# A change to a kernel

A Trainium2 kernel in raw Bass. Each change is traced through the code before it is run; then its result is given, and at the end why.

## The inputs

From the reference program:

~~~python
D_MODEL = 1024
BATCH = 1
SEQ = 512
DEPTH = 1
GRID_W = 64
CTX_LEN = 256
N_MOD = 6
DIFF_HEADS = 4
DIFF_DH = 64
DIFF_VD = 2 * DIFF_DH
ATTN_WIDTH = DIFF_HEADS * DIFF_VD
HY_WIDTH = D_MODEL - ATTN_WIDTH
HY_ORDER = 2
HY_DIRS = 2
HY_EMB_DIM = 33
HY_BANDS = (HY_EMB_DIM - 1) // 2
HY_FILTER_ORDER = 64
HY_DECAY_TARGET = 1e-2
HY_FAST_DECAY_PCT = 0.3
HY_SLOW_DECAY_PCT = 1.5
Q_COLS = DIFF_HEADS * 2 * DIFF_DH
K_COLS = Q_COLS
V_COLS = ATTN_WIDTH
HY_COLS = (HY_ORDER + 1) * HY_WIDTH
IN_COLS = Q_COLS + K_COLS + V_COLS + HY_COLS
MIX_WIDTH = ATTN_WIDTH + HY_WIDTH
D_FF = 2816
SHORT_CONV = 3
ROPE_BASE = 10000.0
QBLOCK = 128
EPS = 1e-6
F32 = jnp.float32
MEM_LEN = 256
MIX_WIDTH_2 = D_MODEL
HGRN_WIDTH = MIX_WIDTH_2 // 2
MLSTM_WIDTH = MIX_WIDTH_2 - HGRN_WIDTH
HGRN_HEADS = 4
HGRN_HEAD_DIM = HGRN_WIDTH // HGRN_HEADS
MLSTM_HEADS = 4
MLSTM_HEAD_DIM = MLSTM_WIDTH // MLSTM_HEADS
CONV_WIDTH = 5
XATTN_HEADS = 4
XATTN_HEAD_DIM = D_MODEL // XATTN_HEADS
CHUNK = 64
def setup_inputs(seed=0):
    out = dict(first_inputs(seed))
    for name, value in second_inputs(seed + 1).items():
        if name != "x":
            out[name + "_2"] = value
    return out
def setup_inputs(seed=0):
    import zlib
    import numpy as np
    out = dict(_drawn_inputs(seed))
    spreads = {}
    factors = {'norm_mix': 8.0,
     'norm_ffn': 8.0,
     'lam_q1': 8.0,
     'lam_k1': 8.0,
     'lam_q2': 3.715,
     'lam_k2': 24.747,
     'subln': 8.0,
     'hy_conv_b': 8.0,
     'hy_freq': 8.0,
     'hy_norm': 8.0,
     'ffn_conv_b': 8.0,
     'norm_xattn_2': 8.0,
     'norm_mem_2': 7.825,
     'hgrn_norm_2': 2.779,
     'mlstm_conv_b_2': 8.0,
     'mlstm_norm_2': 3.15,
     'norm_mlp_2': 6.518}
    for name, (base, spread) in spreads.items():
        noise = np.random.default_rng([zlib.crc32(name.encode()), seed]).standard_normal(out[name].shape)
        drawn = base * np.exp(spread * noise) if base else spread * noise
        out[name] = __import__('jax').numpy.asarray(drawn.astype(out[name].dtype))
    for name, factor in factors.items():
        out[name] = (out[name] * factor).astype(out[name].dtype)
    return out
~~~

## The kernel

This version passes the check below. Parts that the changes do not touch are left out, as marked.

~~~python
import math
from contextlib import ExitStack
import concourse.bass as bass
from concourse import mybir
import numpy as np
F32 = mybir.dt.float32
I32 = mybir.dt.int32
ALU = mybir.AluOpType
ACT = mybir.ActivationFunctionType
AX = mybir.AxisListType.X
P = 128
D = 1024
# ... lines 13 to 35 left out
PARAMS = [("norm_mix", 8), ("norm_ffn", 8), ("final_norm", 8), ("b_mod", 48), ("subln", 1),
          ("hy_conv_w", 36), ("hy_conv_b", 12), ("hy_skip", 8), ("hy_norm", 4),
          ("ffn_conv_w", 66), ("ffn_conv_b", 22), ("hy_b", 3), ("hy_freq", 1), ("cc", 16),
# ... lines 39 to 41 left out
PCOL = {}
NPAR = 0
for _n, _w in PARAMS:
    PCOL[_n] = (NPAR, NPAR + _w)
# ... lines 46 to 232 left out
def transform_tables():
    def turns(a, b, parts):
        return math.pi * (np.outer(a, b) % (2 * parts)) / parts
# ... lines 236 to 247 left out
def two_blocks(nc, io, out_dram):
    tables = {n: nc.inline_tensor(v, name="table_" + n).ap() for n, v in transform_tables().items()}
    jobs = job_plan()
    slabs, slab_list = slab_plan()
    norms = norm_plan()
    split_no = split_plan(slab_list)
    operand_no = operand_plan()
    NJ = len(jobs)
    gate_rows = nc.dram_tensor("gate_rows", (2, 64, L), F32).ap()
    x_rest = nc.dram_tensor("x_rest", (P, KD, L), F32).ap()
    with ExitStack() as ctx:
        def sb(name, shape, dt=F32):
            return ctx.enter_context(nc.sbuf_tensor(name, shape, dt))
        sems = {}
        def sem(name):
            if name not in sems:
                sems[name] = ctx.enter_context(nc.semaphore(name))
            return sems[name]
        R32 = mybir.dt.float32r
        W = sb("weight_slots", [P, 2, 4096])
        W_lo = nc.alloc_sbuf_tensor_at("weight_slots_lo", [P, 2, 4096], R32, offset=nc.sbuf_base - 4 * 2 * 4096)
        TILES = 84
        arena = sb("arena", [P, TILES, 512])
        arena_at = nc.sbuf_base - 4 * TILES * 512
# ... lines 272 to 277 stand in the diff
        mod = sb("mod", [P, 48, 2])
        gain_x = sb("gain_x", [P, KD])
        gain_c = sb("gain_c", [P, KD])
        gain_f = sb("gain_f", [P, KD])
        gain_mix2 = sb("gain_mix2", [P, KD])
        subln = sb("subln_scaled", [P, 1])
        lam = sb("lam", [P, 4])
        stat = sb("softmax_stats", [P, 2, 16])
        refs = sb("hgrn_refs", [P, 4, 16])
        eps = sb("eps", [P, 1])
        neg_taps = sb("neg_taps", [P, NT])
        pool_note = sb("pool_note", [P, 1])
        mod_note = sb("mod_note", [P, 1])
        rstd = sb("rstd", [P, 512])
        PS = [ctx.enter_context(nc.psum_tensor(f"bank{b}", [P, 512], F32)) for b in range(8)]
        def tiles(a, n):
            return arena[:, a:a + n, :]
        def parts(name, a, n):
            return nc.alloc_sbuf_tensor_at(name, [P, n, 512], R32, offset=arena_at + 4 * 512 * a)[:]
        def tile(a):
            return arena[:, a, :]
        def words(a, n):
            k = -(-n // 512)
            return arena[:, a:a + k, :].rearrange("p a b -> p (a b)")[:, 0:n]
        def pc(name, i=0, n=1):
            a = PCOL[name][0] + i
            return par[:, a:a + n]
# ... lines 305 to 322 left out
        w4 = words(46, 2048)
# ... lines 324 to 329 left out
        posT, w123 = tile(60), tile(61)
# ... lines 331 to 335 left out
        sin_u, sin_n = tile(70), tile(71)
        hT = [tile(72), tile(73), tile(74)]
# ... lines 338 to 396 left out
        hm_lo, hm_hi = (parts(n, a, 4).rearrange("p a c -> p (a c)").rearrange("p (k t) -> p k t", k=KD)
                        for n, a in (("hm_lo", 20), ("hm_hi", 24)))
        vmem = words(32, 2 * D).rearrange("p (t e) -> p t e", t=2)
        qx = tiles(36, 8)
        xk_rows = words(58, 2 * D).rearrange("p (t e) -> p t e", t=2)
        pT = tiles(44, 2)
        pbuf = [tile(46), tile(47)]
        ao_lo, ao_hi = parts("ao_lo", 24, 8), parts("ao_hi", 16, 8)
        sq_lo, sq_hi = parts("sq_lo", 16, MH), parts("sq_hi", 32, MH)
        relu = [tile(a) for a in range(58, 62)]
        rsq = [tile(80), tile(81)]
        psum_full = sem("psum_full")
        psum_free = [sem(f"psum_free{b}") for b in range(8)]
        w_landed = [sem("w_landed0"), sem("w_landed1")]
        sq_ready, sq_used, sq_added = sem("sq_ready"), sem("sq_used"), sem("sq_added")
        rstd_ready, normed = sem("rstd_ready"), sem("normed")
        def full(eng, name):
            eng.wait_ge(psum_full, jobs[name] + 1)
            return PS[jobs[name] % 8]
        def done(eng, name):
            eng.wait_ge(psum_full, jobs[name] + 1)
        def free(ins, name):
            ins.then_inc(psum_free[jobs[name] % 8], 1)
        def evicted(eng, name):
            eng.wait_ge(psum_free[jobs[name] % 8], jobs[name] // 8 + 1)
        def conditions(s):
            return 2 if s < 4 else 1
        def loaded(eng, name):
            eng.wait_ge(sem("ld_" + name), 16)
        w_hi, w_lo = sem("w_hi"), sem("w_lo")
        x_hi, x_lo = sem("x_hi"), sem("x_lo")
        def slab_halves(kind, n):
            words_ = FFH[n // 4] * 256 if kind == "down" else 4096
            s = slabs[kind, n][0] % 2
            return [(s, 0, words_ // 2), (s, words_ // 2, words_)]
        def landings(s):
            return 32 * sum(slab_list[t][:2] not in COLUMN_SLABS for t in range(s % 2, s + 1, 2))
        high_parts = {n: [parts(f"weights_hi_in2_{n}_{a}", a, 4) for a in homes] for n, homes in HIGH_HOMES.items()}
        def high_half(kind, n, i):
            if kind == "in2" and n in HIGH_HOMES:
                return high_parts[n][i].rearrange("p a c -> p (a c)")
            s, a, b = slab_halves(kind, n)[i]
            return high(kind, n)[:, a:b]
        def ring_columns(kind, n, m):
            s = slabs[kind, n][0] % 2
            w, lo, hi = (v.rearrange("p (k c) -> p k c", k=KD)[:, :, P * m:P * m + P]
                         for v in (W[:, s, :], W_lo[:, s, :], W_lo[:, 1 - s, :]))
            return w, hi, lo
        low_parts = {key: parts(f"weights_lo_{key[0]}_{key[1]}", a, 8).rearrange("p a c -> p (a c)") for key, a in LOW_TILES.items()}
        def low(kind, n):
            return low_parts[kind, n] if (kind, n) in LOW_TILES else W_lo[:, slabs[kind, n][0] % 2, :]
        def high(kind, n):
            if kind in W_hi_in:
                return W_hi_in[kind]
            return W_hi_in2[n % 2] if kind == "in2" else W_hi[:, slabs[kind, n][0] % 2, :]
        norm_acc = {"norm_ctx": 51, "norm_hy": 60, "norm_ffn": 80, "norm_mid": 80, "norm_mix2": 81, "norm_mem": 83, "norm_xa": 83, "norm_mlp": 83, "norm_fin": 83}
# ... lines 453 to 460 left out
        sq_count, c_ = [], {True: 0, False: 0}
        for name, k, n in sq_list:
            pooled = name in norm_acc
            if (0 if pooled else -1) < k < n - 1:
                c_[pooled] += 1
            sq_count.append(c_[pooled])
        def hgrn_steps():
            return [(hp, lev) for hp in range(2) for lev in [0] + LEVELS + [256, 512]]
        def far_buffers(lev):
            return [t[:, 0:1024] for t in ((Fc, Gc) if lev == 256 else (kf, kb))]
        def near_count(hp, lev):
            return len(LEVELS) * hp + LEVELS.index(lev) + 1
        def step_after(hp, lev):
            return None if lev in (0, 512) else (hp, 2 * lev)
        def step_last_job(hp, lev):
            return f"lv_{2 * hp + 1}_512_1" if lev == 512 else f"lv_{2 * hp + 1}_{lev}"
        block = ctx.enter_context(nc.Block())
        def rows(w, c0, n):
            return w[:, c0:c0 + n].rearrange("(k p) c -> p k c", p=P)
        @block.sync
        def _(sp):
            def load(dst, src, name):
                sp.dma_start(dst, src).then_inc(sem("ld_" + name), 16)
# ... lines 484 to 489 stand in the diff
                if s >= 2:
                    done(sp, slab_list[s - 2][2])
            def k8(s):
                return W[:, s % 2, :].rearrange("p (k c) -> p k c", k=KD)
            def put(s, dst, src):
                h = dst.shape[1] // 2
                for a, b in ((0, h), (h, dst.shape[1])):
                    sp.dma_start(dst[:, a:b], src[:, a:b]).then_inc(w_landed[s % 2], 16)
            def slab(kind, n, w, c0):
                s = slabs[kind, n][0]
                if slab_list[s - 2][:2] in LOW_TILES:
                    sp.wait_ge(w_lo, 2 * split_no[slab_list[s - 2][:2]] + 2)
                else:
# ... lines 503 to 509 stand in the diff
            load(Kdft, tables["dft_k"].rearrange("(t p) f -> p t f", p=P), "dft_k")
            slab("mod", 2, io["w_mod"], 1024)
            slab("mod", 3, io["w_mod"], 1536)
            load(lam_in, io["lam"].partition_broadcast(P).rearrange("p (a d) -> p a d", a=4), "lam")
            load(ctxT, io["ctxT"].rearrange("(k p) t -> p k t", p=P), "ctx")
            load(tiles(82, 2), io["rope"].rearrange("(a p) t -> p a t", p=P), "rope")
            slab("k", 0, io["w_in"], 512)
            slab("q", 0, io["w_in"], 0)
            slab("v", 0, io["w_in"], 1024)
            for n in range(2):
                slab("hy", n, io["w_in"], 1536 + 512 * n)
            for m in range(HC):
                done(sp, f"hy_{HC + m}")
                sp.dma_start(ring_columns("hy", 2, m)[0], rows(io["w_in"], 2560 + P * m, P)).then_inc(sem(f"ld_hy_columns{m}"), 16)
            for m in range(HC):
                done(sp, f"hy_{2 * HC + m}")
                sp.dma_start(ring_columns("mod", 8, m)[0], rows(io["w_mod"], 4096 + P * m, P)).then_inc(sem("ld_mod_columns"), 16)
            load(Zdft, tables["dft_z"].rearrange("(t p) f -> p t f", p=P), "dft_z")
            for n in range(9, 12):
                slab("mod", n, io["w_mod"], 512 * n)
            done(sp, f"wt_{HEADS - 1}_{NT - 1}_1")
            load(Bdft, tables["idft_y"].rearrange("(f p) t -> p f t", p=P), "idft")
            for n in range(2):
                slab("out", n, io["w_out"], 512 * n)
# ... lines 534 to 597 left out
            load(xb, x_rest, "x_back")
# ... lines 599 to 620 left out
        def _(pe):
# ... lines 622 to 631 left out
            def end(ins):
                ins.then_inc(psum_full, 1)
                nxt[0] += 1
# ... lines 635 to 681 left out
            def split_product(name, w, m, op, x2, width=L, order=range(KD)):
                ps = begin(name)
                c = slice(P * m, P * m + P)
# ... lines 685 to 711 left out
            def modulation(s):
# ... lines 713 to 720 left out
                for k in range(KD):
                    g = 32 * (k % 4)
                    ins = mm(ps[g:g + 32, :], silu[:, k, :], w[:, k, :], start=k < 4, stop=k >= KD - 4, tile_position=(0, g))
                end(ins)
            def modulation_columns(s):
                ps = begin(f"modc_{s}")
                if s in SUMMED_MODS:
                    pe.wait_ge(sem("mod_summed"), s - SUMMED_MODS[0] + 1)
                    for m in range(4):
                        ins = mm(ps[:, 2 * m:2 * m + 1], mod_acc[s % 2][:, P * m:P * m + P], ones[:, 0:1], start=True, stop=True)
                else:
                    if s == 0:
                        pe.wait_ge(sem("pick_ready"), 1)
                    evicted(pe, f"mod_{s}")
                    for m in range(4):
                        ins = mm(ps[:, 2 * m:2 * m + 2], mod_row[s % 2][:, P * m:P * m + P], pick[:], start=True, stop=True)
                end(ins)
            def input_squares(k0, k1):
                ps = open_bank("norm_x") if k1 < KD else begin("norm_x")
                for k in range(k0, k1):
                    i = sq_at["norm_x", k]
                    pe.wait_ge(sq_ready, i + 1)
                    ins = mm(ps[:], ones[:], sq[i % 2], start=k == 0, stop=k == KD - 1)
                    if k < KD - 1:
                        ins.then_inc(sq_used, 1)
                if k1 == KD:
                    end(ins)
            pe.wait_ge(sem("ones_ready"), 1)
# ... lines 749 to 759 stand in the diff
            pe.wait_ge(sem("sin_done"), 3)
            loaded(pe, "w4")
            for o in range(2):
                for t in range(NT):
                    if (o, t) == (1, 2):
# ... lines 765 to 772 stand in the diff
                modulation(2 * o + 1)
            loaded(pe, "dft_k")
            for n, (o, c, m) in enumerate(SPECTRA):
                pe.wait_ge(sem("filter_ready"), NT * (o + 1))
                src = (Psum_f if c == "re" else Diff_f)[o]
                f0 = (256 if c == "im" else 0) + P * m
                for parity in range(2):
                    ps = begin(f"K{'EO'[parity]}{c}_{o}_{m}")
                    for t in range(2):
                        ins = mm(ps[:], Kdft[:, 2 * parity + t, f0:f0 + P], src[:, 2 * parity + t, :], start=t == 0, stop=t == 1)
                    end(ins)
                if n == 0:
                    modulation_columns(2)
                    modulation_columns(3)
            norm_sum("norm_ctx", CTX)
            first_products("k", "hx1", (hx1_hi, hx1_lo))
            def token_product(name, t, op, hi, lo, w):
                ps = begin(name)
                c = slice(P * t, P * t + P)
                for k in range(KD):
                    operand(op, k)
                    ins = mm3(ps[:], hi[:, k, c], lo[:, k, c], w[0][:, k, :], w[1][:, k, :], k == 0, k == KD - 1)
                end(ins)
            w = split_slab("k", 0)
# ... lines 797 to 885 left out
            for o in range(2):
# ... lines 887 to 897 left out
                loaded(pe, "dft_z")
# ... lines 899 to 909 left out
                loaded(pe, "idft")
# ... lines 911 to 975 left out
            cols = [slice(P * m, P * m + P) for m in range(HC)]
# ... lines 977 to 1053 left out
            def projection(n, kind, m):
# ... lines 1055 to 1065 left out
                t = slice(P * m, P * m + P)
# ... lines 1067 to 1179 left out
            for n in range(XH * NT + 2):
# ... lines 1181 to 1192 left out
                for m, k0, k1 in XQ_PARTS.get(n, ()):
                    ps = begin(f"xq_{4 + m}") if k1 == KD else open_bank(f"xq_{4 + m}")
                    c = slice(P * m, P * m + P)
# ... lines 1196 to 1200 left out
                for m, k0, k1 in XO_PARTS.get(n, ()):
                    w = split_half("xo", 0)
                    ps = begin(f"out3a_{m}") if k1 == KD // 2 else open_bank(f"out3a_{m}")
                    c = slice(P * m, P * m + P)
# ... lines 1205 to 1237 left out
            def mlp_part(first, q):
                for n in range(4):
# ... lines 1240 to 1252 left out
                    for m, j in enumerate(js):
                        c = slice(P * m, P * m + P)
# ... lines 1255 to 1267 left out
        def _(act):
            A = nc.scalar.activation
            def copy(out, name, src):
                full(act, name)
                free(A(out, src, ACT.Copy), name)
            def log_exp_tables():
                act.preload_act_table_set("natural_log_exp_and_others")
            def split_w(kind, n, halves=(0, 1)):
# ... lines 1276 to 1279 left out
                for i in halves:
# ... lines 1281 to 1304 left out
                dst = tile(norm_acc[name]) if name in norm_acc and k == 0 else sq[i % 2]
                A(dst[:, 0:width], src, ACT.Square, **({} if scale is None else {"scale": scale})).then_inc(sq_ready, 1)
            def norm_squares(name, src, width=L, before=None):
                at = norm_names.index(name)
                if at and name in norm_acc:
                    done(act, norm_names[at - 1])
                for k in range(norms[name][1]):
                    if before:
                        before(k)
                    square_tile(name, k, src(k), width)
            def norm_factor(name, width=L, features=D):
                first = norms[name][0]
                ps = full(act, name)
                if first:
                    act.wait_ge(normed, first)
                free(A(rstd[:, 0:width], ps[:, 0:width], ACT.Ln, scale=1.0 / features, bias=eps[:]), name)
                evicted(act, name)
                A(rstd[:, 0:width], rstd[:, 0:width], ACT.Exp, scale=-0.5).then_inc(rstd_ready, 1)
            def norm_stat(name, src, width=L, features=D, before=None):
                norm_squares(name, src, width, before)
                norm_factor(name, width, features)
            loaded(act, "par")
            act.wait_ge(sem("ones_ready"), 1)
            act.wait_ge(sem("silu_zero"), 1)
# ... lines 1329 to 1335 stand in the diff
                    for k in range(4 * n, 4 * n + 4):
                        square_tile("norm_x", k, xin[:, k, :], L)
            def mod_rows_out(s):
                if s in (2, 3, 8, 9):
                    done(act, f"modc_{s - 2}")
                copy(mod_row[s % 2], f"mod_{s}", PS[jobs[f"mod_{s}"] % 8][:])
            log_exp_tables()
            loaded(act, "delta")
            loaded(act, "neg_taps")
            def decays(o):
                for i in range(8 * o, 8 * o + 8):
                    if i == 2:
                        norm_factor("norm_x")
                    t, d = i // 2 % 4, i % 2
                    if i >= 2:
                        evicted(act, f"h4_{(i - 2) // 8}_{(i - 2) // 2 % 4}_{d}")
                    A(dec[i % 2], delta[:, 512 * (2 * o + d):512 * (2 * o + d) + 512], ACT.Exp,
                      scale=neg_taps[:, t:t + 1]).then_inc(sem("dec_ready"), 1)
            def spectrum_out(o, c, m):
                dst = (Kre if c == "re" else Kim)[o]
                copy(dst[:, m, :], f"KE{c}_{o}_{m}", PS[jobs[f"KE{c}_{o}_{m}"] % 8][:])
            decays(0)
            for s in (0, 1):
                mod_rows_out(s)
# ... lines 1360 to 1375 left out
            loaded(act, "ctx")
# ... lines 1377 to 1383 left out
            def heads_out(c, n):
                for m in range(HEADS):
# ... lines 1386 to 1388 left out
                    free(A(raw[:, m, :], ps[:], ACT.Copy), f"{c}_{m}")
# ... lines 1390 to 1400 left out
            def hyena_mid(m):
                ps = full(act, f"hy_{m}")
                A(u[:, m, :], ps[:], ACT.Identity, scale=pc("hy_conv_w", 12 + m), bias=pc("hy_conv_b", m)).then_inc(sem("hy_mid"), 1)
# ... lines 1404 to 1482 left out
            def gelu_tiles(half, i, u_, following):
# ... lines 1484 to 1493 left out
                for n in (2 * u_, 2 * u_ + 1):
# ... lines 1495 to 1500 left out
                    def w(name, c):
                        a = PCOL[name][0] + c + t0 + n
                        return par[:, bass.ds(a + 4 * i, 1)] if dyn else par[:, a + 4 * i:a + 4 * i + 1]
# ... lines 1504 to 1529 left out
            for k in range(KD):
# ... lines 1531 to 1534 left out
                square_tile("norm_mix2", k, x[:, k, :], scale=pc("final_norm", k))
# ... lines 1536 to 1541 left out
            free(A(r_mid, ps[:], ACT.Ln, scale=1.0 / D, bias=eps[:]), "norm_mid")
# ... lines 1543 to 1553 left out
            A(zg, zg, ACT.Identity, bias=pc("gate_b"))
            for m in range(HC):
                evicted(act, f"hq_{m}")
                q = q2[:, 512 * m:512 * m + 512]
                A(q, q, ACT.Silu, bias=pc("b_in_2", m))
            log_exp_tables()
            steps = hgrn_steps()
            def own_keys(hp):
# ... lines 1562 to 1565 left out
                c = slice(1024 * hp, 1024 * hp + 1024)
                for dst, src in zip(AB[0], (kf, kb)):
                    A(dst, src[:, c], ACT.Exp).then_inc(sem("own_keys"), 1)
            for d, kind in enumerate(("ff", "fb")):
                for m in range(HC):
# ... lines 1571 to 1574 left out
                    A(zbuf[n % 2], ps[:], ACT.Identity, bias=pc("b_in_2", 4 + n)).then_inc(sem("z_ready"), 1)
                    A(ebuf[n % 2], ps[:], ACT.Abs, bias=pc("b_in_2", 4 + n)).then_inc(psum_free[jobs[f"{kind}_{m}"] % 8], 1)
# ... lines 1577 to 1587 left out
            def far_out(h):
# ... lines 1589 to 1595 left out
                free(A(s[:, :, 512:640], pv[:, 1], ACT.Copy), name)
                for g in range(2):
# ... lines 1598 to 1600 left out
                    free(A(sv[:, 2 * g:2 * g + 2, 256 * (1 - g):256 * (1 - g) + 256], ps[:].rearrange("p (j t) -> p j t", j=2),
# ... lines 1602 to 1643 left out
            def projection_out(n, kind, m):
                if kind in ("hi", "mv"):
                    return
                b = pc("b_in_2", 4 * COLUMNS[kind] + m)
                ps = full(act, f"{kind}_{m}")
                if kind in ("hg", "mo"):
                    if kind == "mo":
                        act.wait_ge(sem("conv_done"), HC + m + 1)
                    free(A(mix2[:, m + 4 * (kind == "mo"), :], ps[:], ACT.Identity, bias=b), f"{kind}_{m}")
                else:
                    raw_ = mk if kind == "mq" else mk_raw
                    free(A(raw_[:, m, :], ps[:], ACT.Identity, bias=b), f"{kind}_{m}")
                if kind in ("mq", "mk"):
# ... lines 1657 to 1660 left out
                    A(o[:, m, :], raw_[:, m, :], ACT.Identity, scale=pc("mlstm_conv_w_2", 16 + c0 + m),
                      bias=pc("mlstm_conv_b_2", c0 + m)).then_inc(sem("conv_mid"), 1)
# ... lines 1663 to 1725 left out
            free(A(acol[:, 0:256], ps[:, 0:256], ACT.Copy), "acol")
            evicted(act, "acol")
            A(acol[:, 256:512], acol[:, 0:256], ACT.Copy, scale=-1.0).then_inc(sem("acol_minus"), 1)
            def decay(h, d, c):
# ... lines 1730 to 1744 left out
                for n, j in enumerate(order):
                    b = slice(P * j, P * j + P)
# ... lines 1747 to 1753 left out
                if h == 0:
                    free(ins, name)
# ... lines 1756 to 1804 left out
            loaded(act, "mem")
# ... lines 1806 to 1861 left out
            def high_mlp(k):
                A(mlp_hi[:, k, :], xb[:, k, :], ACT.Copy, scale=pc("norm_mlp_2", k)).then_inc(x_hi, 1)
# ... lines 1864 to 1891 left out
        def _(dve):
            V = nc.vector
            links = [0]
            def link(ins):
                links[0] += 1
                ins.then_inc(sem("dve_step"), 1)
                dve.wait_ge(sem("dve_step"), links[0])
# ... lines 1899 to 1903 left out
                for k in range(n):
                    if before:
                        before(k)
                    V.scalar_tensor_tensor(dst(k), src(k), gain(k), rstd[:, 0:width], ALU.mult, ALU.mult).then_inc(normed, 1)
            def split_w(kind, n, halves=(0, 1)):
                no = split_no[kind, n]
                for i in halves:
                    s, a, b = slab_halves(kind, n)[i]
                    dve.wait_ge(w_hi, 2 * no + i + 1)
                    V.tensor_tensor(low(kind, n)[:, a:b], W[:, s, a:b], high_half(kind, n, i).bitcast(F32), ALU.subtract).then_inc(w_lo, 1)
            def split_columns(n, m):
                dve.wait_ge(sem("columns_hi"), HC * (n - RING) + m + 1)
                w, hi, lo = ring_columns("in2", n, m)
                V.tensor_tensor(lo, w, hi.bitcast(F32), ALU.subtract).then_inc(sem("columns_lo"), 1)
            def split_x(name, k, lo, value, hi, shift=None):
                dve.wait_ge(x_hi, operand_no[name, k] + 1)
                if shift is None:
                    ins = V.tensor_tensor(lo, value, hi.bitcast(F32), ALU.subtract)
                else:
                    ins = V.scalar_tensor_tensor(lo, value, shift, hi.bitcast(F32), ALU.add, ALU.subtract)
                return ins.then_inc(x_lo, 1)
            loaded(dve, "par")
            TWO_PI = 2 * math.pi
            c1 = float(np.float32(6.28125))
# ... lines 1928 to 1946 stand in the diff
                evicted(dve, f"KE{c}_{o}_{m}")
                ps = full(dve, name)
                if c == "re":
                    V.tensor_tensor(k[:, 2 + m, :], k[:, m, :], ps[:], ALU.subtract)
                else:
                    V.tensor_tensor(k[:, 2 + m, :], ps[:], k[:, m, :], ALU.subtract)
                free(V.tensor_tensor(k[:, m, :], k[:, m, :], ps[:], ALU.add), name)
            def mod_column(s):
                ps = full(dve, f"modc_{s}")
                n = 2 if s < 4 else 1
                b = pc("b_mod", 4 * s, 4).unsqueeze(2).to_broadcast([P, 4, n])
                free(V.tensor_tensor(mod[:, 4 * s:4 * s + 4, 0:n], ps[:, 0:8].rearrange("p (m c) -> p m c", c=2)[:, :, 0:n], b, ALU.add), f"modc_{s}")
            def mod_products(s, rows_):
                acc = mod_acc[s % 2]
                for k in rows_:
                    i = KD * (s - SUMMED_MODS[0]) + k
                    dve.wait_ge(sem(f"ld_mod_row{i % 4}"), 16 * (i // 4 + 1))
                    row = mod_ring[i % 4]
                    g = silu[:, k, 0:1]
                    if k == 0:
                        done(dve, f"modc_{s - 2}")
                        V.tensor_scalar(acc, row, g, None, ALU.mult).then_inc(sem("mod_added"), 1)
                    else:
                        dve.wait_ge(sem("mod_added"), i)
# ... lines 1971 to 1976 left out
            for n in range(3):
                sine_argument(n)
                if n == 0:
                    loaded(dve, "con")
                    V.tensor_reduce(pick[:], ident.rearrange("p (j r) -> p r j", r=32)[:, 0:2, :], AX, ALU.add).then_inc(sem("pick_ready"), 1)
            for o in range(2):
                for t in range(NT):
# ... lines 1984 to 1996 left out
                    link(V.tensor_tensor(pd, pf, hb, ALU.subtract))
# ... lines 1998 to 2001 left out
            loaded(dve, "lam")
# ... lines 2003 to 2010 left out
            link(V.scalar_tensor_tensor(gain_x[:], mod[:, 8:16, 0], 1.0, pc("norm_mix", 0, 8), ALU.add, ALU.mult))
            link(V.scalar_tensor_tensor(gain_c[:], mod[:, 8:16, 1], 1.0, pc("norm_mix", 0, 8), ALU.add, ALU.mult))
# ... lines 2013 to 2030 left out
            link(V.tensor_tensor(lam[:, 3:4], lam[:, 1:2], lam[:, 0:1], ALU.subtract))
            link(V.tensor_scalar(lam[:, 2:3], lam[:, 3:4], -LAM_INIT, None, ALU.add))
            link(V.tensor_scalar(subln[:], pc("subln"), 1.0 - LAM_INIT, None, ALU.mult))
            loaded(dve, "rope")
            split_w("q", 0)
            def rope(c, dst, n):
                for m in range(HEADS):
# ... lines 2038 to 2043 left out
                    free(V.tensor_tensor(b_, ps[:], sin, ALU.mult), f"{c}rot_{m}")
# ... lines 2045 to 2060 left out
            def hyena_taps(m):
                dve.wait_ge(sem("hy_mid"), m + 1)
                ps = full(dve, f"hy_{m}")
                w = [pc("hy_conv_w", 12 * i + m) for i in (0, 2)]
                link(V.scalar_tensor_tensor(u[:, m, 1:L], ps[:, 0:L - 1], w[0], u[:, m, 1:L], ALU.mult, ALU.add))
                free(V.scalar_tensor_tensor(u[:, m, 0:L - 1], ps[:, 1:L], w[1], u[:, m, 0:L - 1], ALU.mult, ALU.add), f"hy_{m}")
# ... lines 2067 to 2098 left out
            for n in range(HEADS * NT):
# ... lines 2100 to 2104 left out
                for columns_ in HY_SPLITS.get(n, ()):
                    dve.wait_ge(sem("hy_columns_hi"), HC * (columns_[0] - 1) + columns_[1] + 1)
                    w, hi, lo = ring_columns("hy", *columns_)
                    V.tensor_tensor(lo, w, hi.bitcast(F32), ALU.subtract).then_inc(sem("hy_columns_lo"), 1)
# ... lines 2109 to 2117 left out
            def fold(o, c):
# ... lines 2119 to 2123 left out
                V.tensor_tensor(folded[:, c, 1, :], z[:, 0:256], z[:, 511:255:-1], ALU.subtract).then_inc(sem("fold_done"), 1)
# ... lines 2125 to 2129 left out
            for o in range(2):
                if o:
                    done(dve, "y_0_3")
                for m in range(HC):
# ... lines 2134 to 2139 left out
                    free(V.tensor_tensor(Y[:, 4 + m, :], zr[:], Kim[o][:, m, :], ALU.mult), re)
                    zi = full(dve, im)
                    V.tensor_tensor(ta, zi[:], Kim[o][:, m, :], ALU.mult).then_inc(sem("spec"), 1)
                    free(V.tensor_tensor(tb, zi[:], Kre[o][:, m, :], ALU.mult), im)
                    if (o, m) == (0, 1):
                        head_norm(HEADS - 1)
                    if m == HC - 1:
                        dve.wait_ge(sem("spec"), 2 * (HC * o + m + 1))
                        V.tensor_tensor(Y[:, m, :], Y[:, m, :], ta, ALU.subtract).then_inc(sem("y_last"), 1)
# ... lines 2149 to 2154 left out
                for c in range(HC):
                    name = f"y_{o}_{c}"
                    ps = full(dve, name)
                    z, skip = u[:, c, :], pc("hy_skip", HC * o + c)
# ... lines 2159 to 2162 left out
                    free(V.tensor_tensor(left, left, ps[:, 256:512], ALU.subtract), name)
# ... lines 2164 to 2168 left out
            normalise("norm_hy", lambda k: u[:, k, :], lambda k: pc("hy_norm", k), lambda k: mix[:, 4 + k, :])
# ... lines 2170 to 2173 left out
            loaded(dve, "x2")
            for m in range(KD):
                ps = full(dve, f"out_{m}")
                free(V.scalar_tensor_tensor(x[:, m, :], ps[:], mod[:, 16 + m, 0:1], x[:, m, :], ALU.mult, ALU.add), f"out_{m}")
                if m % 4 == 0:
                    split_w(*(("out", 1) if m == 0 else ("up", 0)))
            link(V.scalar_tensor_tensor(gain_f[:], mod[:, 32:40, 0], 1.0, pc("norm_ffn", 0, 8), ALU.add, ALU.mult))
            V.tensor_tensor(gain_mix2[:], pc("final_norm", 0, KD), pc("norm_mix_2", 0, KD), ALU.mult).then_inc(sem("gain_mix2"), 1)
# ... lines 2182 to 2184 left out
            def gate_tiles(half, i, u_, following):
# ... lines 2186 to 2188 left out
                if following is None:
                    s, no = slabs["up", n0][0] + u_ + 1, split_no["up", n0] + u_ + 1
                    for e, (a_, b_) in enumerate(((0, 2048), (2048, 4096))):
                        dve.wait_ge(w_hi, 2 * no + e + 1 + 4 * i)
                        V.tensor_tensor(W_lo[:, s % 2, a_:b_], W[:, s % 2, a_:b_], W_hi[:, s % 2, a_:b_].bitcast(F32),
                                        ALU.subtract).then_inc(w_lo, 1)
                else:
                    split_w(*following)
                for n in (2 * u_, 2 * u_ + 1):
                    ja = j0 + 2 * n
                    jb = ja + 1
                    def w(c):
                        a_ = PCOL["ffn_conv_w"][0] + c + t0 + n
                        return par[:, bass.ds(a_ + 4 * i, 1)] if dyn else par[:, a_ + 4 * i:a_ + 4 * i + 1]
# ... lines 2203 to 2210 left out
                for n in (2 * u_, 2 * u_ + 1):
# ... lines 2212 to 2215 left out
                    V.tensor_tensor(lo, f, hi.bitcast(F32), ALU.subtract).then_inc(sem("ff_lo"), 1)
            def gained_low(k):
                dve.wait_ge(x_hi, operand_no["xg", k] + 1)
                V.scalar_tensor_tensor(xg_lo[k], x[:, k, :], gain_mix2[:, k:k + 1], xg_hi[:, k, :].bitcast(F32),
                                       ALU.mult, ALU.subtract).then_inc(x_lo, 1)
            def half_out(kind, half, gain, after):
                for m in range(KD):
# ... lines 2223 to 2227 left out
                    free(V.scalar_tensor_tensor(x[:, m, :], ps[:], g, x[:, m, :], ALU.mult, ALU.add), f"{kind}_{n}")
# ... lines 2229 to 2232 left out
                    if half and m == 1:
                        dve.wait_ge(sem("wgate_hi"), 1)
                        V.tensor_tensor(wgate_lo, wgate, wgate_hi.bitcast(F32), ALU.subtract).then_inc(sem("wgate_lo"), 1)
# ... lines 2236 to 2257 left out
            free(V.tensor_tensor(r_mix, r_mix, r_mid, ALU.mult), "norm_mix2")
# ... lines 2259 to 2266 left out
            for name, dst in [("gates", zg)] + [(f"hq_{m}", q2[:, 512 * m:512 * m + 512]) for m in range(HC)]:
                ps = full(dve, name)
                free(V.tensor_tensor(dst, ps[:], rstd[:], ALU.mult), name)
            dve.wait_ge(normed, sum(norms["norm_mix2"]))
            def own_keys(hp):
                c = slice(1024 * hp, 1024 * hp + 1024)
# ... lines 2273 to 2275 left out
                link(V.tensor_tensor(kf[:, c], Fc[:, c], kf[:, c], ALU.subtract))
# ... lines 2277 to 2279 left out
            for d, (lf, kk, C) in enumerate(((lff, kf, Fc), (lfb, kb, Gc))):
                for m in range(HC):
                    n = HC * d + m
                    c = slice(512 * m, 512 * m + 512)
                    dve.wait_ge(sem("z_ready"), n + 1)
                    dve.wait_ge(sem("fe"), 2 * n + 2)
                    link(V.scalar_tensor_tensor(lf[:, c], zbuf[n % 2], 0.0, ebuf[n % 2], ALU.min, ALU.subtract))
                    V.tensor_tensor(kk[:, c], lf[:, c], zbuf[n % 2], ALU.subtract)
                    ins = V.tensor_tensor_scan(C[:, c], reset, lf[:, c], 0.0, ALU.mult, ALU.add)
                    if d:
                        link(ins)
                        link(V.tensor_copy(refs[:, 1, NT * m:NT * m + NT], C[:, c].rearrange("p (j t) -> p j t", t=P)[:, :, P - 1]))
                        ins = V.tensor_tensor(C[:, c], C[:, c], lf[:, c], ALU.subtract)
# ... lines 2293 to 2297 left out
                    if n in MID_TILES:
                        for k in MID_TILES[n]:
                            V.scalar_tensor_tensor(x[:, k, :], x[:, k, :], pc("final_norm", k), r_mid, ALU.mult, ALU.mult).then_inc(normed, 1)
# ... lines 2301 to 2319 left out
            def exponents(hp, lev):
# ... lines 2321 to 2327 left out
                V.tensor_tensor(Al, ref(Fc, 0, hp, lev), Fl, ALU.subtract)
                V.tensor_tensor(Ar, Gr, ref(Gc, 1, hp, lev), ALU.subtract).then_inc(sem("EA_ready"), 1)
                V.tensor_tensor(Bl, ref(Gc, 1, hp, lev), Gl, ALU.subtract)
                V.tensor_tensor(Br, Fr, ref(Fc, 0, hp, lev), ALU.subtract).then_inc(sem("EB_ready"), 1)
# ... lines 2332 to 2343 left out
            def near_out(hp, lev):
                for e in range(2):
# ... lines 2346 to 2350 left out
                    if lev == 0:
                        if hp:
                            done(dve, f"ho_{h - 2}")
                        free(V.tensor_copy(o, d_), name)
                    else:
# ... lines 2356 to 2358 left out
                        free(V.copy_predicated(o, mk_, d_), name)
            groups = [[(hp, lev)] for hp in range(2) for lev in [0] + LEVELS]
            groups = groups[:8] + [[(0, 256), (0, 512)]] + groups[8:] + [[(1, 256), (1, 512)]]
            def projection_out(kind, m):
                if kind in ("hi", "mv"):
                    o, b = (Vh, hrow) if kind == "hi" else (Vm, mrow)
                    ps = full(dve, f"{kind}_{m}")
                    free(V.tensor_tensor(o[:, m, :], ps[:], b, ALU.add), f"{kind}_{m}")
            def convolution(kind, m):
                r_, o, c0 = (mk, mq, 0) if kind == "mq" else (mk_raw, mk, HC)
                w = [pc("mlstm_conv_w_2", 8 * i + c0 + m) for i in range(5)]
# ... lines 2370 to 2377 left out
            def head_normed(h):
                rstd_is(f"norm_ho_{h}")
                b = ho_buf[h % 2]
                V.scalar_tensor_tensor(b, b, pc("hgrn_norm_2", h), rstd[:], ALU.mult, ALU.mult).then_inc(normed, 1)
# ... lines 2382 to 2400 left out
            for n, kind in enumerate(PROJECTIONS):
                for m in range(HC):
                    if (n, m) == (0, 0):
                        loaded(dve, "masks")
                        link(V.tensor_copy(masks[:], masks_f))
                        loaded(dve, "bias_rows")
# ... lines 2407 to 2438 left out
            link(V.scalar_tensor_tensor(m_lf[0:64, :], m_lf[0:64, :], 0.0, m_e[0:64, :], ALU.min, ALU.subtract))
            one = ones[:, 0:1]
            done(dve, "lv_3_512_1")
            def scans(out, src, op):
                for d in range(2):
                    r = slice(32 * d, 32 * d + 32)
# ... lines 2445 to 2449 left out
            V.tensor_tensor(m_a[0:64, :], m_ig[0:64, :], m_F[0:64, :], ALU.subtract).then_inc(sem("gate_a"), 1)
# ... lines 2451 to 2460 left out
            def head_scores(h, d, c):
                if h:
                    done(dve, f"den_{h - 1}_{c}")
                for n, j in enumerate(range(NT) if d == 0 else range(NT - 1, -1, -1)):
# ... lines 2465 to 2475 left out
                    else:
                        if n == 0:
                            dve.wait_ge(sem("S_ready"), NT * (h + 1))
                        free(ins, f"g_{h}_{j}")
            def head_limit(h, d):
# ... lines 2481 to 2483 left out
                free(V.tensor_tensor(m_den[d], den[:], m_den[d], ALU.max), f"den_{h}_{'fb'[d]}")
            def head_sum(h, d):
# ... lines 2486 to 2488 left out
                free(V.tensor_tensor(m_t if d else m_h[h % 2], num[:], m_den[d], ALU.mult), f"num_{h}_{c}")
            def lstm_out(h):
                rstd_is(f"norm_mo_{h}")
                r_ = m_h[h % 2]
                link(V.scalar_tensor_tensor(r_, r_, pc("mlstm_norm_2", h), rstd[:], ALU.mult, ALU.mult))
# ... lines 2494 to 2534 left out
            def residual(kind, tiles_):
                for m in tiles_:
                    ps = full(dve, f"{kind}_{m}")
                    free(V.tensor_tensor(xb[:, m, :], ps[:], xb[:, m, :], ALU.add), f"{kind}_{m}")
            loaded(dve, "x_back")
# ... lines 2540 to 2542 left out
            normalise("norm_mem", lambda k: memT[:, k, :], lambda k: pc("norm_mem_2", k), lambda k: hm[:, k, :], MEM)
# ... lines 2544 to 2552 left out
            normalise("norm_xa", lambda k: xb[:, k, :], lambda k: pc("norm_xattn_2", k), lambda k: xq_in[:, k, :])
# ... lines 2554 to 2560 left out
            def heads_low(h):
                for e in range(2):
# ... lines 2563 to 2565 left out
                    free(V.tensor_tensor(ao_lo[:, k, :], ps[:], ao_hi[:, k, :].bitcast(F32), ALU.subtract), f"xo_{h}_{e}")
# ... lines 2567 to 2589 left out
            def low_mlp(ks):
                for k in ks:
                    evicted(dve, f"out3_{k}")
                    dve.wait_ge(x_hi, operand_no["mlp", k] + 1)
                    V.scalar_tensor_tensor(xn_lo[:, k, :], xb[:, k, :], pc("norm_mlp_2", k), mlp_hi[:, k, :].bitcast(F32),
                                           ALU.mult, ALU.subtract).then_inc(x_lo, 1)
# ... lines 2596 to 2608 left out
            def mlp_part(q, last):
                for n in range(4):
# ... lines 2611 to 2613 left out
                    if not (last and n == 3):
                        s = s0 + n + 1
                        for e, (a, b) in enumerate(((0, 2048), (2048, 4096))):
                            dve.wait_ge(w_hi, 2 * (w0 + n + 1) + e + 1 + 8 * q)
                            V.tensor_tensor(W_lo[:, s % 2, a:b], W[:, s % 2, a:b], W_hi[:, s % 2, a:b].bitcast(F32),
                                            ALU.subtract).then_inc(w_lo, 1)
                    if n < 2:
                        for m in range(4 * n, 4 * n + 4):
# ... lines 2622 to 2628 left out
                            V.tensor_tensor(sq_lo[:, m, :], rsq[m % 2], sq_hi[:, m, :].bitcast(F32), ALU.subtract).then_inc(sem("sq_lo"), 1)
# ... lines 2630 to 2641 left out
            normalise("norm_fin", lambda k: xb[:, k, :], lambda k: pc("norm_final_2", k), lambda k: hx[:, k, :])
        @block.gpsimd
        def _(pool):
# ... lines 2645 to 2647 left out
            def load(dst, src, name):
                pool.dma_start(dst, src).then_inc(sem("ld_" + name), 16)
# ... lines 2650 to 2667 left out
            def spectrum_sums(o):
                for m in range(HC - 1):
                    ta, tb = hyt[m % 2]
                    pool.wait_ge(sem("spec"), 2 * (HC * o + m + 1))
                    G.tensor_tensor(Y[:, m, :], Y[:, m, :], ta, ALU.subtract).then_inc(sem("y_added"), 1)
# ... lines 2673 to 2677 left out
            def split_half(kind, n, e):
                s, a, b = slab_halves(kind, n)[e]
                pool.wait_ge(w_hi, 2 * split_no[kind, n] + e + 1)
                G.tensor_tensor(W_lo[:, s, a:b], W[:, s, a:b], W_hi[:, s, a:b].bitcast(F32), ALU.subtract).then_inc(w_lo, 1)
# ... lines 2682 to 2684 left out
            load(x, io["xT"].rearrange("(k p) t -> p k t", p=P), "x2")
# ... lines 2686 to 2699 left out
            load(masks_f, io["masks"].rearrange("p (n t) -> p n t", t=P), "masks")
            done(pool, "fb_3")
            load(tiles(82, 2), io["bias_rows"].partition_broadcast(P).rearrange("p (a t) -> p a t", a=2), "bias_rows")
            done(pool, "ho_3")
            load(tri, io["tri"].rearrange("p (d t) -> p d t", d=2), "tri")
            loaded(pool, "tri")
# ... lines 2706 to 2717 left out
            load(memT, io["memT"].rearrange("(k p) t -> p k t", p=P), "mem")
# ... lines 2719 to 2724 left out
def shape_constants():
    f32 = np.float32
    con = np.zeros((P, NCON), f32)
    con[:, slice(*CCOL["ident"])] = np.eye(P)
# ... lines 2729 to 2732 left out
    con[:, slice(*CCOL["swap"])] = swap
# ... lines 2734 to 2736 left out
    con[:, slice(*CCOL["neg_t"])] = -times.reshape(NT, P).T
# ... lines 2738 to 2747 left out
    w = (f32(2.0 * math.pi) * np.arange(L, dtype=f32)[:, None] / f32(L)).astype(f32)
# ... lines 2749 to 2754 left out
    arg = 2 * math.pi * (np.outer(k, k) % (2 * L)) / (2 * L)
# ... lines 2756 to 2765 left out
def kernel(**inputs):
# ... lines 2767 to 2769 left out
    par = np.zeros((P, NPAR), np.float32)
    def put(name, cols, rows=P):
        lo, hi = PCOL[name]
        par[:rows, lo:hi] = cols
# ... lines 2774 to 2777 left out
    put("hy_b", np.stack([a["hy_b1"][0], a["hy_b2"][0], a["hy_b3"][0]], 1), 64)
    put("hy_freq", a["hy_freq"].reshape(64, 1), 64)
# ... lines 2780 to 2782 left out
    lo = PCOL["gate_b"][0]
    for g in range(4):
        par[32 * g:32 * g + 4, lo] = b_in[4608 + 4 * g:4612 + 4 * g]
    w123 = np.zeros((64, 192), np.float32)
    w123[:33, 0:64] = a["hy_w1"][0]
    w123[:, 64:128] = a["hy_w2"][0]
    w123[:, 128:192] = a["hy_w3"][0]
    arrays = {
        "params": par, "xT": a["x"][0].T, "ctxT": a["ctx"][0].T, "memT": a["mem_2"][0].T,
        "hy_w123": w123, "hy_w4": a["hy_w4"][0],
# ... lines 2793 to 2800 left out
    io = {n: nc.dram_tensor("in_" + n, v.shape, mybir.dt.from_np(v.dtype), kind="ExternalInput").ap() for n, v in arrays.items()}
# ... lines 2802 to 2805 left out
~~~

## The check

Each version is built for the chip and then run in the instruction-level simulator with its race detector on. The run must end, and the outputs must be finite and agree with the reference within bounds. A version can fail by a data race, a semaphore race, a deadlock, NaN or inf, wrong values, a read of memory that it has not written, or a refusal by the build. The simulator fills memory that was never written with NaN and refuses most reads of bytes that still belong to an earlier tile.

## Change 1, to the kernel above

~~~diff
--- before.py
+++ after.py
@@ -272,6 +272,7 @@
         par = sb("params", [P, NPAR])
         con = sb("consts", [P, NCON])
         ones = sb("ones", [P, P])
+        hy_par = sb("hy_par", [P, 4])
         silu = sb("silu_c", [P, KD, 32])
         masks = nc.alloc_sbuf_tensor_at("level_masks", [P, len(LEVELS), P], mybir.dt.uint8, offset=nc.sbuf_base - 4 * 32 * KD)
         pick = sb("pick_rows", [P, 2])
@@ -484,6 +485,10 @@
             load(par[:], io["params"], "par")
             load(tile(60)[0:33, :], io["pos"], "pos")
             load(w123[0:64, 0:192], io["hy_w123"], "w123")
+            hy_cols = io["params"][0:64, PCOL["hy_b"][0]:PCOL["hy_freq"][1]]
+            for e in range(2):
+                load(hy_par[64 * e:64 * e + 64, :], hy_cols, "hy_par")
+            load(w123[64:128, 0:192], io["hy_w123"], "w123")
             load(con[:], io["consts"], "con")
             load(neg_taps[:], tables["neg_taps"], "neg_taps")
             def slot_free(s):
@@ -503,7 +508,8 @@
                     slot_free(s)
                 put(s, k8(s), rows(w, c0, 512))
             load(xin, io["xT"].rearrange("(k p) t -> p k t", p=P), "x")
-            load(w4[0:64, :], io["hy_w4"], "w4")
+            for e in range(2):
+                load(w4[64 * e:64 * e + 64, :], io["hy_w4"], "w4")
             load(delta, io["delta"].partition_broadcast(P), "delta")
             slab("mod", 0, io["w_mod"], 0)
             slab("mod", 1, io["w_mod"], 512)
@@ -749,11 +755,18 @@
             loaded(pe, "pos")
             loaded(pe, "w123")
             ps = begin("h1")
-            end(mm(ps[0:64, :], w123[0:33, 0:64], posT[0:33, :].rearrange("p (i e) -> p e i", e=2), start=True, stop=True))
+            halves = [slice(64 * e, 64 * e + 64) for e in range(2)]
+            for e in range(2):
+                ins = mm(ps[halves[e], 0:256], w123[0:33, 0:64], posT[0:33, :].rearrange("p (i e) -> p e i", e=2)[:, e, :],
+                         start=True, stop=True, tile_position=(0, 64 * e))
+            end(ins)
             for n in (1, 2):
                 pe.wait_ge(sem("sin_done"), n)
                 ps = begin(f"h{n + 1}")
-                end(mm(ps[0:64, :], w123[0:64, 64 * n:64 * n + 64], hT[n - 1][0:64, :], start=True, stop=True))
+                for e in range(2):
+                    ins = mm(ps[halves[e], 0:256], w123[halves[e], 64 * n:64 * n + 64], hT[n - 1][halves[e], 0:256],
+                             start=True, stop=True, tile_position=(64 * e, 64 * e))
+                end(ins)
                 if n == 1:
                     input_squares(0, KD // 2)
             input_squares(KD // 2, KD)
@@ -765,8 +778,9 @@
                         modulation_columns(0)
                     for d in range(2):
                         ps = begin(f"h4_{o}_{t}_{d}")
-                        end(mm(ps[:], hT[2][0:64, P * t:P * t + P], w4[0:64, 512 * (2 * o + d):512 * (2 * o + d) + 512],
-                               start=True, stop=True))
+                        e = t // 2
+                        end(mm(ps[:], hT[2][halves[e], P * (t % 2):P * (t % 2) + P],
+                               w4[halves[e], 512 * (2 * o + d):512 * (2 * o + d) + 512], start=True, stop=True))
                 if o == 1:
                     modulation_columns(1)
                 modulation(2 * o)
@@ -1329,7 +1343,7 @@
             A(silu[:, :, 0:2], pc("cc", 0, 16).rearrange("p (k c) -> p k c", c=2), ACT.Silu).then_inc(sem("silu_ready"), 1)
             for n in range(3):
                 act.wait_ge(sem("sin_arg"), n + 1)
-                A(hT[n][0:64, :], sin_u[0:64, :], ACT.Sin).then_inc(sem("sin_done"), 1)
+                A(hT[n][:, 0:256], sin_u[:, 0:256], ACT.Sin).then_inc(sem("sin_done"), 1)
                 if n == 0:
                     loaded(act, "x")
                 if n < 2:
@@ -1928,19 +1942,19 @@
             c2 = float(np.float32(TWO_PI - c1))
             c3 = float(np.float32(TWO_PI - c1 - c2))
             MAGIC = 1.5 * 2.0 ** 23
-            a = PCOL["hy_b"][0]
-            fq = pc("hy_freq")[0:64]
+            fq = hy_par[:, 3:4]
+            loaded(dve, "hy_par")
             def sine_argument(n):
                 ps = full(dve, f"h{n + 1}")
-                free(V.tensor_scalar(sin_u[0:64, :], ps[0:64, :], par[0:64, a + n:a + n + 1], fq, ALU.add, ALU.mult), f"h{n + 1}")
+                free(V.tensor_scalar(sin_u[:, 0:256], ps[:, 0:256], hy_par[:, n:n + 1], fq, ALU.add, ALU.mult), f"h{n + 1}")
                 evicted(dve, f"h{n + 1}")
-                link(V.tensor_scalar(sin_n[0:64, :], sin_u[0:64, :], 1.0 / TWO_PI, None, ALU.mult))
-                link(V.tensor_scalar(sin_n[0:64, :], sin_n[0:64, :], MAGIC, None, ALU.add))
-                link(V.tensor_scalar(sin_n[0:64, :], sin_n[0:64, :], MAGIC, None, ALU.subtract))
+                link(V.tensor_scalar(sin_n[:, 0:256], sin_u[:, 0:256], 1.0 / TWO_PI, None, ALU.mult))
+                link(V.tensor_scalar(sin_n[:, 0:256], sin_n[:, 0:256], MAGIC, None, ALU.add))
+                link(V.tensor_scalar(sin_n[:, 0:256], sin_n[:, 0:256], MAGIC, None, ALU.subtract))
                 for c in (c1, c2, c3):
-                    link(V.scalar_tensor_tensor(sin_u[0:64, :], sin_n[0:64, :], -c, sin_u[0:64, :], ALU.mult, ALU.add))
+                    link(V.scalar_tensor_tensor(sin_u[:, 0:256], sin_n[:, 0:256], -c, sin_u[:, 0:256], ALU.mult, ALU.add))
                 pi = float(np.nextafter(np.float32(math.pi), np.float32(0)))
-                V.tensor_scalar(sin_u[0:64, :], sin_u[0:64, :], pi, -pi, ALU.min, ALU.max).then_inc(sem("sin_arg"), 1)
+                V.tensor_scalar(sin_u[:, 0:256], sin_u[:, 0:256], pi, -pi, ALU.min, ALU.max).then_inc(sem("sin_arg"), 1)
             def spectrum_pair(o, c, m):
                 name = f"KO{c}_{o}_{m}"
                 k = (Kre if c == "re" else Kim)[o]
~~~

### Trace

1. The hunks, in order.
- Allocation: `hy_par = sb("hy_par", [P, 4])`, 16 bytes per partition, placed before `silu`.
- SP, first: `hy_cols`, two loads named `"hy_par"`, and a second load named `"w123"` into partitions 64 to 127.
- SP, second: `w4` is loaded twice under one name, into partitions 0 to 63 and 64 to 127.
- PE `h1`, `h2`, `h3`: two matmuls each, into partition halves of one bank, 256 columns, with explicit `tile_position`.
- PE `h4`: the operands come from half `e = t // 2`, columns `P * (t % 2)`.
- ACT: the `Sin` covers `[:, 0:256]` on 128 partitions.
- DVE: `fq = hy_par[:, 3:4]`, `loaded(dve, "hy_par")`, and the sine reduction on `[:, 0:256]` with `hy_par[:, n:n + 1]`.

2. Allocation. Does the new tensor disturb `masks`, which is placed at `nc.sbuf_base - 4 * 32 * KD`? That expression points back over `silu`, P x KD x 32 words, and `silu` is still the allocation just before it. `hy_par` lies below both. Growth is 16 bytes per partition (alignment aside), so no space sum is needed. `hy_cols` spans `PCOL["hy_b"][0]` to `PCOL["hy_freq"][1]`; in `PARAMS`, `("hy_b", 3), ("hy_freq", 1)` are adjacent, so it is 4 columns wide. Source [64, 4] and destination [64, 4] agree. Columns 0 to 2 are biases and column 3 is the frequency, as `hy_par[:, n:n + 1]` and `hy_par[:, 3:4]` need.

3. Token order. `h1` half e takes `posT[...]` rearranged `"p (i e) -> p e i"` at e, so half 0 holds the 256 even positions and half 1 the odd ones. Before, the 512 columns were even then odd. For `h4`, t=0 reads half 0 columns 0:128, t=1 half 0 columns 128:256, t=2 half 1 columns 0:128, t=3 half 1 columns 128:256. Those match old columns 0:128, 128:256, 256:384 and 384:512. The spectrum's `Kdft[:, 2 * parity + t, ...]` keeps its meaning. Values are right if the bytes have landed.

4. PE operands. For `h1`, K is 33 on partitions 0 to 32, output partitions start at 0 and 64, and `tile_position` is (0, 0) and (0, 64): column matches output start. For `h2`, e=1 has both inputs on partitions 64 to 127 and output at 64, position (64, 64), matching. For `h4`, e=1 has both operands starting at 64 and the output at 0; no position is given there, so it rests on the start partitions. Stationary width 64 or 128 and moving width 256 or 512 fit one bank.

5. Do the two matmuls of `h2` collide in their bank? They sit in different row tiles, (0, 0) and (64, 64). The Trainium skill's PSUM page quotes AWS that different row tiles may not access one bank at once, but its measured TensorE collision is within one bank and one 32-partition quadrant. Here outputs occupy quadrants 0 and 1 against 2 and 3. The clearing by `start=True` also stops at the quadrants written, so neither half disturbs the other. Whether the check applies the stricter rule is not shown. This remains a minor doubt.

6. One completion mark per `h` job? `end(ins)` puts one increment on the second matmul. The skill's TensorE page states that MATMULs complete in program order, so the first half is complete too. The evicting read `ps[:, 0:256]` covers exactly the two written halves.

7. ACT and DVE ranges. `sin_u[:, 0:256]` is written on all 128 partitions before it is read, `sin_n` likewise, and `hT[n][:, 0:256]` is written before both halves are read. The chain `sin_arg` to `sin_done` is unchanged in count: 3 increments each. Operands start at partition 0 in SBUF, and the one PSUM input is `ps`. This closes.

8. Now the new loads. SP's helper is `sp.dma_start(dst, src).then_inc(sem("ld_" + name), 16)`, and the reader's is `eng.wait_ge(sem("ld_" + name), 16)`. For `hy_par`, trip e=0 adds 16 and trip e=1 adds 16: the total is 32. DVE executes `loaded(dve, "hy_par")`, which asks for 16. Does anything make the 16 mean both halves? Between the two issues SP has no wait. `load` takes no count, and `loaded` is not altered by the diff. So the wait can pass with one of two loads landed.

9. Could queue order rescue it, so that 16 means the first load? The skill's DMA page says completion is not FIFO per issuing engine, and that two DMAs in flight sharing a semaphore can fill the count from a mixture of their engines' increments. So the threshold of 16 can be met by increments of e=0, of e=1, or of both partly. Even with strict order the second half would be uncovered: `V.tensor_scalar(sin_u[:, 0:256], ps[:, 0:256], hy_par[:, n:n + 1], fq, ...)` reads partitions 64 to 127, whose writer is the e=1 DMA.

10. Does another wait cover that DMA? `loaded(dve, "par")` covers the params load only. `full(dve, "h1")` waits on PE, which waited on `pos` and `w123`. The `w123` wait is itself at 16 of 32, so it does not show that its second load, which is issued after both `hy_par` loads, has landed. Nothing printed orders the e=1 write with the read.

11. `w123`. Loads go to partitions 0 to 63 and 64 to 127, both on `ld_w123`, total 32; PE waits 16 once, before `h1`. With the two in flight together, different increments can meet it. `h1` reads partitions 0 to 32, from the first load; `h2` with e=1 reads `w123[64:128, 64:128]`, from the second, after only `sin_done` 1. No wait for 32 stands in the printed lines.

12. `w4`. The same: two loads, total 32, `loaded(pe, "w4")` at 16, then `h4` for t=2 reads `w4[64:128, ...]`. This is a third instance.

13. Contrast with code that does share a semaphore: `put` adds 16 twice per slab, and `landings` counts 32 per slab. The `hy` column loads, waited for singly, carry separate names, `ld_hy_columns{m}` for each m. The new code adopts the doubled increment without a doubled threshold.

14. Weighing. Layout, indices, matmul operands and space hold. The certain fault is that three waits at 16 stand on semaphores receiving 16 from each of two unordered DMAs. The consequence is also an unordered read of the second half (a data race), and possibly a read of unwritten bytes, but the ambiguous wait comes before either read in program order: at `loaded(pe, "w123")` and `loaded(dve, "hy_par")`. The forecast is a semaphore race, with a data race on `hy_par` or `w123` as the nearest alternative.

Verdict before the run: it fails with a semaphore race (chance of passing: 4 in 100).

### Result

The version failed with a semaphore race.

~~~text
SemaphoreRace: PE (I-462) waits for semaphore $122 ld_w123 >= 16, which can be met by SP (I-109) (incremented it to 16) and also by SP (I-112) (incremented it to 32): on hardware the wait may pass after either.
~~~

## Trying a fix

Step 11 found this: PE (I-462) is `loaded(pe, "w123")`, waiting `$122` >= 16; SP (I-109) and SP (I-112) are the two `w123` loads, reaching 16 and 32. Steps 8 and 12 name the same slip for `hy_par` and `w4`; all three waits need 32.

~~~diff
--- before.py
+++ after.py
@@ -424,5 +424,5 @@
             return 2 if s < 4 else 1
         def loaded(eng, name):
-            eng.wait_ge(sem("ld_" + name), 16)
+            eng.wait_ge(sem("ld_" + name), 32 if name in ("hy_par", "w123", "w4") else 16)
         w_hi, w_lo = sem("w_hi"), sem("w_lo")
         x_hi, x_lo = sem("x_hi"), sem("x_lo")
~~~

Each of the three semaphores receives exactly 32, so a wait for 32 needs both DMAs and covers both partition halves. SP issues both loads of each name without waiting for their readers, so no deadlock follows. Left-out uses of the names through `loaded` get the same threshold. What remains is a fault hidden behind the first: likely candidates are the two row tiles of `h2` in one bank, or a left-out user of the upper partitions of the arena tiles. Chance of passing: 80 in 100.

The patched version passed the check.

The run confirms that waits at 32 on `hy_par`, `w123` and `w4` clear the check, though no run tested the three apart, and the patched version was not run on a chip. The patch cures the fault and gives up no part of the change: each wait now needs both loads. It ties the count to three names inside `loaded`; passing a count at the three calls would also do. The forecast's left-out users were a guess.

## Why change 1 failed

The rule that decides the case is on the Trainium skill's DMA page: completions of two DMAs are not ordered, and with two in flight on one semaphore a wait can pass on a mixture of their increments; only the full count means that all data landed.

Before the change, `w123` and `w4` had one load each, so 16 was the total, and `hy_par` did not exist. By that page a chip could be harmed: `h1` reads `w123[0:33, 0:64]` and `h2` reads `w123[64:128, ...]`, and either could find its half not landed.

The trace in hindsight. Steps 8 to 12 decided it, and they hold.

The doubt of step 5, two row tiles in one bank, is settled for the simulator: the patched version keeps both matmuls and passed. For the chip it is not run.

To carry over. When a change splits one DMA load into two under the same semaphore name, recompute the total increment and check every wait on that name. A wait may ask for less than the whole only where the increments that it leaves out are ordered after the wait, or after the increments that it counts, and where its reader needs only the data of the counted loads.
